# A change to a kernel

A Trainium2 kernel in raw Bass. Each change is traced through the code before it is run; then its result is given, and at the end why.

## The inputs

From the reference program:

~~~python
D_MODEL = 2048
BATCH = 1
SEQ = 256
DEPTH = 1
HEAD_DIM = 128
MIX_WIDTH = D_MODEL
A_HEADS = MIX_WIDTH // (2 * HEAD_DIM)
B_HEADS = MIX_WIDTH // (2 * HEAD_DIM)
A_WIDTH = A_HEADS * HEAD_DIM
B_WIDTH = B_HEADS * HEAD_DIM
DIFF_DIM = HEAD_DIM // 2
IN_WIDTH = 3 * A_WIDTH + 3 * B_WIDTH
DILATED_CONFIGS = ((128, 1), (512, 4), (2048, 16))
ROPE_THETA = 500000.0
ROPE_FRACTION = 4
D_FF = ((-(-8 * D_MODEL // 3) + 255) // 256) * 256
Q_BLOCK = 128
RMS_EPS = 1e-6
SUBLN_EPS = 1e-5
NEG_INF = -1e30
FOX_HEADS = 8
FOX_HD = 128
FOX_WIDTH = FOX_HEADS * FOX_HD
MLSTM_HEADS = 4
MLSTM_DQK = 128
MLSTM_DV = 256
MLSTM_QK_WIDTH = MLSTM_HEADS * MLSTM_DQK
MLSTM_V_WIDTH = MLSTM_HEADS * MLSTM_DV
MLSTM_CHUNK = 64
D_FF_2 = 5632
CONV_W = 3
EPS = 1e-6
OFF_FQ = 0
OFF_FK = OFF_FQ + FOX_WIDTH
OFF_FV = OFF_FK + FOX_WIDTH
OFF_FF = OFF_FV + FOX_WIDTH
OFF_MQ = OFF_FF + FOX_HEADS
OFF_MK = OFF_MQ + MLSTM_QK_WIDTH
OFF_MV = OFF_MK + MLSTM_QK_WIDTH
OFF_MO = OFF_MV + MLSTM_V_WIDTH
def setup_inputs(seed=0):
    out = dict(first_inputs(seed))
    for name, value in second_inputs(seed + 1).items():
        if name != "x":
            out[name + "_2"] = value
    return out
def setup_inputs(seed=0):
    import zlib
    import numpy as np
    out = dict(_drawn_inputs(seed))
    spreads = {}
    factors = {'lambda_qk': 8.0,
     'subln': 3.917,
     'norm_ffn': 3.302,
     'q_norm_g_2': 4.08,
     'k_norm_g_2': 3.201,
     'm_i_bias_2': 64.0,
     'conv_b_2': 4.135}
    for name, (base, spread) in spreads.items():
        noise = np.random.default_rng([zlib.crc32(name.encode()), seed]).standard_normal(out[name].shape)
        drawn = base * np.exp(spread * noise) if base else spread * noise
        out[name] = __import__('jax').numpy.asarray(drawn.astype(out[name].dtype))
    for name, factor in factors.items():
        out[name] = (out[name] * factor).astype(out[name].dtype)
    return out
~~~

## The kernel

This version passes the check below. Parts that the changes do not touch are left out, as marked.

~~~python
from contextlib import ExitStack
import math
import concourse.bass as bass
from concourse import mybir
F32 = mybir.dt.float32
F32R = mybir.dt.float32r
ALU = mybir.AluOpType
ACT = mybir.ActivationFunctionType
X = mybir.AxisListType.X
P = 128
D = 2048
S = 256
NT = S // P
KT = D // P
HEADS = 8
M_HEADS = 4
M_DV = 256
HALF = HEADS * P
FF = 5632
# ... lines 20 to 24 left out
UK = 2
W = 512
NS = 4
# ... lines 28 to 35 left out
NG = HEADS + 2 * M_HEADS
G_ATTN, G_FFN, G_FINAL, G_NORM1, G_NORM2 = (KT * j for j in range(5))
G_SUBLN, G_Q, G_K, G_M = 5 * KT, 5 * KT + 1, 5 * KT + 2, 5 * KT + 3
N_GAIN = G_M + 2 * M_HEADS
CONV_T = 2 * FF // P
def plan():
    phases, unit, by_act, by_dve = {}, 0, 0, 0
    def add(name, units, act, dve):
# ... lines 44 to 66 stand in the diff
HEAD_STEPS = (0, 1, 4, 5, 8)
LAST_DIL_STEPS = (1, 2, 4, 5, 7)
MLSTM_STEPS = (1, 3, 7, 8, 12)
FOX_M_STEPS, FOX_A_STEPS = (2, 3, 6, 7, 9), (2, 3, 5, 6, 7)
N_SPLIT = PH["out_b"][0] + NS
N_CONST = 5 + NS
N_SMALL = 21
X_BEHIND = (0, 2, 3)
START_BANKS = (4, 5, 6, 7, 2, 3, 4, 5)
FREE = 3
def at(i, c, step):
    return c if i is None else i * step + c
class Head:
    def __init__(self, i, first, per):
        self.i, self.first, self.per = i, first, per
    def num(self, scale=1, c=0):
# ... lines 83 to 91 left out
        self.qk_T = one("qk_T")
# ... lines 93 to 105 left out
        self.ms = one("ms")
        self.rstd = one("rstd")
# ... lines 108 to 111 left out
def two_blocks(nc, a, out):
    ctx = ExitStack()
    with ctx:
        def sb(name, shape, dt=F32):
            return ctx.enter_context(nc.sbuf_tensor(name, [P, *shape], dt))
        def sem(name):
            return ctx.enter_context(nc.semaphore(name))
        x = sb("x", [NT, D])
        xT_hi, xT_lo = sb("xT_hi", [KT * S], F32R), sb("xT_lo", [KT * S], F32R)
        yT_hi, yT_lo = sb("yT_hi", [KT * S], F32R), sb("yT_lo", [KT * S], F32R)
        raw = [sb(f"raw{j}", [UK, W]) for j in range(NS)]
        w_hi = [sb(f"w_hi{j}", [UK, W], F32R) for j in range(NS)]
        w_lo = [sb(f"w_lo{j}", [UK, W], F32R) for j in range(NS)]
        z1, z2 = sb("z1", [NT, C3]), sb("z2", [NT, C3])
        ident, tri, ones = sb("ident", [P]), sb("tri", [P]), sb("ones", [P])
# ... lines 127 to 132 left out
        conv = sb("conv", [4 * CONV_T])
# ... lines 134 to 141 left out
        prob = sb("prob", [NT * 2 * S])
# ... lines 143 to 145 left out
        junk = sb("junk", [W])
        neg_max, top = sb("neg_max", [NT, 2]), sb("top", [NT])
        den, rden = sb("den", [2, NT]), sb("rden", [2, NT])
        coef, floor = sb("coef", [NT]), sb("floor", [NT])
        head_ss, head_ms, head_rstd = sb("head_ss", [4]), sb("head_ms", [4]), sb("head_rstd", [4])
        eps_diff, eps_mlstm, eps_fox = (sb(n, [4]) for n in ("eps_diff", "eps_mlstm", "eps_fox"))
        part_ss = sb("part_ss", [NT, 4])
# ... lines 153 to 159 stand in the diff
        gates_T = y[0:NG, 0, :]
        h_norm = prob[:, 2 * S:4 * S].rearrange("p (t n) -> p t n", t=NT)
# ... lines 162 to 176 stand in the diff
        fresh = [z2f[:, 2 * D + g * NT * W:2 * D + (g + 1) * NT * W].rearrange("p (t n) -> p t n", t=NT) for g in range(2)]
        merged = z1f[:, 0:NT * D].rearrange("p (t n) -> p t n", t=NT)
        gm_buf = z1f[:, NT * D:NT * (D + W)].rearrange("p (t n) -> p t n", t=NT)
        ga_buf = [[z2[:, 0, 0:W], z2[:, 1, 0:W]], [z2[:, 0, HALF:HALF + W], z2[:, 0, 2 * HALF:2 * HALF + W]],
                  [z1f[:, NT * (D + W):][:, t * W:(t + 1) * W] for t in range(NT)], [gm_buf[:, t, :] for t in range(NT)]]
        conv_rows = z2f[0:CONV_T, 0:4 * P].rearrange("p (j c) -> p j c", j=4)
        lam_in = z2f[:, 4 * P:6 * P].rearrange("p (j c) -> p j c", j=4)
        lam_prod = z2f[:, 6 * P:7 * P].rearrange("p (j c) -> p j c", j=2)
        gain_rows = z2f[:, 7 * P:9 * P].rearrange("p (j c) -> p j c", j=2)
        sq_out0, sq_out1 = (v[:, D:3 * D].rearrange("p (t n) -> p t n", t=NT) for v in (z2f, z1f))
        raw_landed = [sem(f"raw_landed{j}") for j in range(NS)]
        hi_ready, lo_ready = sem("hi_ready"), sem("lo_ready")
        slot_used = sem("slot_used")
        by_act, by_dve = sem("evac_by_act"), sem("evac_by_dve")
        x_landed = [sem(f"x_landed{j}") for j in range(4)]
        rows_landed, ident_landed = sem("rows_landed"), sem("ident_landed")
        small_landed, gate_w_landed, final_landed = sem("small_landed"), sem("gate_w_landed"), sem("final_landed")
        const_set = sem("const_set")
        rows_T, gain_ready, gain_step = sem("rows_T"), sem("gain_ready"), sem("gain_step")
        kt_T, kt_hi, kt_lo = sem("kt_T"), sem("kt_hi"), sem("kt_lo")
        x_sq, part_sq, ss_ready = sem("x_sq"), sem("part_sq"), sem("ss_ready")
# ... lines 198 to 208 stand in the diff
        cum_done, cum_read, decay_ready = sem("cum_done"), sem("cum_read"), sem("decay_ready")
        diag_ready, decay_bc, den_part, floor_ready = sem("diag_ready"), sem("decay_bc"), sem("den_part"), sem("floor_ready")
        norm_step, gates_copied = sem("norm_step"), sem("gates_copied")
        x2_ready, warm = sem("x2_ready"), sem("warm")
        stored = sem("stored")
        hb = HeadSems(sem, "diff", ("masked", "raw_max"))
        ha = HeadSems(sem, "dil", ("raw_max", "coef", "mixed", "sq", "ms", "rstd"))
        hm = HeadSems(sem, "mlstm", ("rope",))
        hf = HeadSems(sem, "fox", ("rope", "row_max", "coef", "mixed"))
        block = ctx.enter_context(nc.Block())
        ds = bass.ds
        def rows(w, k0=0, k1=None):
            r = w[k0:w.shape[0] if k1 is None else k1].rearrange("(u k p) n -> u p k n", k=UK, p=P)
            return [r[j] for j in range(r.shape[0])]
        def nothing(u):
            pass
        def multiplied(name, i, units, step):
            return slot_used, at(i, NS + PH[name][0] + units, step)
        def evac_free(sem_, name, col, i, g):
            return sem_, at(i, FREE + PH[name][col] + 2 * g - 2, 4)
        BY_ACT, BY_DVE = 1, 2
        SUMMED = {base: PH[name][BY_DVE] for base, name in ((KT, "out_a"), (2 * KT, "ffn1_down2"), (4 * KT, "out2"))}
        CAUSAL_COLS = ((0, 0, P), (1, P, S))
        @block.sync
        def _(sp):
# ... lines 234 to 243 left out
            def heads_turn(name, i, c0, behind=None):
                cols = a["w_in"][0][:, c0:c0 + C3].rearrange("(u k p) (c n) -> u k p c n", k=UK, p=P, c=3)
                n = PH[name][0]
                for g in range(2):
                    for u in range(8):
                        src = [cols[u][k][:, :, ds(at(i, g * P, 2 * P), P)] for k in range(UK)]
# ... lines 250 to 256 left out
            def stream(name, loops, parts):
                step = sum(len(units) for units, _, _ in parts)
# ... lines 259 to 295 left out
            for i in range(2):
                for j in range(8):
                    n = PH["out_b"][0] + j
                    src, c = rows(w_out, HALF, D)[j % 4], (2 * i + j // 4) * W
# ... lines 300 to 310 left out
            def ffn(name, w_gate, w_up, up0, w_down):
                f0 = 0
                for t, width in enumerate(THIRDS):
                    stream(f"{name}_up{t}", width // W, [
                        (rows(w_gate), lambda i: i * W + f0, W), (rows(w_up), lambda i: i * W + (up0 + f0), W)])
                    pairs(f"{name}_down{t}", 2, rows(w_down, f0, f0 + width), 0, W)
                    f0 += width
# ... lines 318 to 328 left out
            for g in range(4):
                cols = slice(g * W, (g + 1) * W)
                sp.wait_ge(by_dve, FREE + PH["ffn2_down2"][BY_DVE] + 2 * g + 2)
# ... lines 332 to 334 left out
        def _(pe):
            def by_token(acc, src, kt, n, k, width, first, last):
                hi, lo = src
                for t in range(NT):
                    q = slice(kt * S + t * P, kt * S + (t + 1) * P)
                    o = acc[t][:, 0:width]
                    pe.matmul(o, hi[:, q], w_hi[n % NS][:, k, 0:width], start=first, stop=False)
# ... lines 342 to 357 stand in the diff
                    pe.wait_ge(*also)
                for u in range(units):
                    n = PH[name][0] + u0 + u
                    if ready:
                        ready(u)
# ... lines 363 to 372 stand in the diff
                return lambda u: pe.wait_ge(kt_lo, base + UK * (u + 1))
            def turn_qk(s, h):
                pe.wait_ge(s.staged, h.upto())
                if s is hm:
                    pe.wait_ge(hm.y_lo, h.num(2, FREE))
                for c in range(2):
                    for t in range(NT):
                        mm = pe.transpose(ps[4][:, c * S + t * P:c * S + (t + 1) * P], stage[:, t, c, :], ident[:])
                mm.then_inc(s.qk_T, 1)
            def turn_p(s, src, blocks):
                for j, c in enumerate(blocks):
                    mm = pe.transpose(ps[4][:, j * P:(j + 1) * P], src[:, c:c + P], ident[:])
                mm.then_inc(s.p_T, 1)
            def values(s, h, z, col, width, blocks):
# ... lines 387 to 389 left out
                for t in range(NT):
                    keys = [kt for kt in range(2) if (t, kt) in blocks]
                    for kt in keys:
                        j = blocks[t, kt]
                        mm = pe.matmul(ps[7][:, t * width:(t + 1) * width], pT[:, j * P:(j + 1) * P],
                                       z[:, kt, ds(col, width)], start=kt == keys[0], stop=kt == keys[-1])
                mm.then_inc(s.pv, 1)
            def turn_y(s, h, bank, c0, tiles):
                pe.wait_ge(s.y, h.upto(2))
                for e in range(tiles):
                    for t in range(NT):
                        c = c0 + e * S + t * P
                        mm = pe.transpose(bank[:, c:c + P], y[:, t, e * P:(e + 1) * P], ident[:])
# ... lines 403 to 407 left out
            def start_T(j):
                for c in range(2):
                    for t in range(NT):
                        kt = 2 * j + c
                        mm = pe.transpose(ps[START_BANKS[j]][:, c * S + t * P:c * S + (t + 1) * P], x[:, t, kt * P:(kt + 1) * P], ident[:])
# ... lines 413 to 484 left out
                def behind(u):
                    diff_head(u + 6, Head(i, -2, 2))
                    diff_head(u - 2, Head(i, -1, 2))
                    diff_head(u - 10, Head(i, 0, 2))
                heads_turn("in_b", i, behind)
            def behind(u):
                diff_head(u + 6, Head(0, 6, 0))
                diff_head(u - 2, Head(0, 7, 0))
                dil_head(u - 10, Head(0, 0, 0))
            heads_turn("in_a", 0, behind)
            with pe.Fori(1, 4) as i:
                def behind(u):
                    dil_head(u + 6, Head(i, -2, 2))
                    dil_head(u - 2, Head(i, -1, 2))
                    dil_head(u - 10, Head(i, 0, 2))
                heads_turn("in_a", i, behind)
            def behind(u):
                dil_head(u + 6, Head(0, 6, 0))
                dil_head(u, Head(0, 7, 0), LAST_DIL_STEPS)
# ... lines 504 to 547 left out
                    def up_turn(i, behind):
                        for g in range(2):
                            group(up, i, 16, g, 8, xT, 0, evac_free(by_dve, up, BY_DVE, i, g), ready=tiles_ready(KT), behind=behind)
                    def behind(u):
                        if u == 1 and t == 0:
                            turn_x(3, KT)
                    up_turn(0, behind)
                    with pe.Fori(1, n_fg) as i:
                        def behind(u):
                            if u == 1:
                                turn_act(up, fg0 - 1, i)
                        up_turn(i, behind)
                    def first(u):
                        if u == 1:
                            pe.wait_ge(by_dve, FREE + PH[down][BY_DVE])
                            turn_act(up, fg0 - 1, n_fg)
                    def act_ready(u):
                        pe.wait_ge(tok_lo, FREE + 2 * (fg0 + u // 2 + 1))
# ... lines 566 to 575 left out
            def behind(u):
                if u == 1:
                    turn_x(3, 2 * KT)
# ... lines 579 to 601 left out
            def behind(u):
                if u == 0:
                    gates()
                if u == 3:
                    gates_back()
                if u == 8:
                    cumulate()
# ... lines 609 to 611 left out
            with pe.Fori(0, 4) as i:
                h = Head(i, 0, 1)
                def behind(u):
# ... lines 615 to 622 left out
                    if u == u_scores:
                        pe.wait_ge(hm.qkT, h.upto(2))
                        for t, c, n in CAUSAL_COLS:
                            mm = pe.matmul(ps[6][:, c:c + n], qkT[:, 0, t * P:(t + 1) * P], qkT[:, 1, 0:n], start=True, stop=True)
# ... lines 627 to 636 left out
            def fox_head(u, h, at_units):
# ... lines 638 to 640 left out
                if u == u_scores:
                    pe.wait_ge(hf.qkT, h.upto(2))
                    pe.wait_ge(diag_ready, h.upto(2, 2 * M_HEADS + 2))
                    for t, c, n in CAUSAL_COLS:
                        pe.matmul(ps[6][:, c:c + n], qkT[:, 0, t * P:(t + 1) * P], qkT[:, 1, 0:n], start=True, stop=False)
                        for kt in range(t + 1):
                            mm = pe.matmul(ps[6][:, c + kt * P:c + (kt + 1) * P], ones[:], diag[:, kt, :],
# ... lines 648 to 656 left out
            pe.wait_ge(hm.y_lo, FREE + 2 * M_HEADS)
            with pe.Fori(0, 4) as i:
                def behind(u):
                    fox_head(u, Head(i, 0, 1), FOX_M_STEPS)
                group("gate_m", i, 12, 0, 8, xT, 0, (by_act, at(i, FREE + PH["gate_m"][BY_ACT] - 2, 2)), behind=behind,
                      also=(hf.y_lo, Head(i, 0, 1).num(1, FREE)))
                group("gate_m", i, 12, 1, 4, yT, HEADS, (by_dve, at(i, FREE + PH["gate_m"][BY_DVE], 2)), behind=behind, u0=8)
            pe.wait_ge(by_act, FREE + PH["gate_a"][BY_ACT])
            with pe.Fori(0, 2) as i:
                def behind(u):
                    for g in range(2):
                        fox_head(u - 8 * g, Head(i, M_HEADS + g, 2), FOX_A_STEPS)
                for g in range(2):
                    group("gate_a", i, 16, g, 8, xT, 0, evac_free(by_act, "gate_a", BY_ACT, i, g), behind=behind,
                          also=(by_dve, FREE + PH["gate_a"][BY_DVE]) if g else None)
            pe.wait_ge(by_act, FREE + PH["proj_a"][BY_ACT] - 2)
            merge = 3 * KT, (fresh_ready, 0)
# ... lines 674 to 707 stand in the diff
            def split(n, i, step, width=W):
                loads = UK if n < N_SPLIT else 1
                before = 0 if n < N_SPLIT else (UK - 1) * N_SPLIT // NS
                act.wait_ge(raw_landed[n % NS], at(i, 16 * (loads * (n // NS + 1) + before), 16 * loads * step // NS))
                act.wait_ge(slot_used, at(i, n + 1, step))
                nc.scalar.activation(w_hi[n % NS][:, :, 0:width], raw[n % NS][:, :, 0:width], ACT.Copy).then_inc(hi_ready, 1)
            def turn(name, i, units, behind=nothing, width=W, ahead=True):
                for u in range(units):
                    if ahead or u + NS < units:
                        split(PH[name][0] + NS + u, i, units, width if u + NS < units else W)
                    behind(u)
# ... lines 719 to 721 left out
            def start_tile(kt):
# ... lines 723 to 725 left out
                nc.scalar.activation(xT_hi[:, kt * S:(kt + 1) * S], ps[START_BANKS[kt // 2]][:, kt % 2 * S:(kt % 2 + 1) * S],
                                     ACT.Copy, scale=gain[:, G_ATTN + kt:G_ATTN + kt + 1]).then_inc(kt_hi, 1)
# ... lines 728 to 733 left out
            def evac(name, i, g, dst, col, width, scale, func=ACT.Copy, step=16):
                act.wait_ge(*multiplied(name, i, 8 * (g + 1), step))
                for t in range(NT):
                    o = dst[t] if isinstance(dst, list) else dst[:, t, ds(col, width)]
                    nc.scalar.activation(o, pair[g][t][:, 0:width], func,
                                         scale=scale[:, t:t + 1]).then_inc(by_act, 1)
# ... lines 740 to 746 left out
            def squares(s, h, width, scale):
                act.wait_ge(s.rden, h.upto())
                act.wait_ge(s.pv, h.upto())
                for t in range(NT):
                    nc.scalar.activation(junk[:, t * width:(t + 1) * width], ps[7][:, t * width:(t + 1) * width], ACT.Square,
                                         scale=scale[:, t:t + 1], accum_out=head_ss[:, t:t + 1]).then_inc(s.sq, 1)
# ... lines 753 to 806 left out
                def behind(u):
                    diff_head(u + 6, Head(i, -2, 2))
                    diff_head(u - 2, Head(i, -1, 2))
                    diff_head(u - 10, Head(i, 0, 2))
                    heads_out(u, "in_b", i, z1)
                turn("in_b", i, 16, behind, WH)
            act.wait_ge(gain_ready, 3)
            def behind(u):
                diff_head(u + 6, Head(0, 6, 0))
                diff_head(u - 2, Head(0, 7, 0))
                dil_head(u - 10, Head(0, 0, 0))
                heads_out(u, "in_a", 0, z2)
            turn("in_a", 0, 16, behind, WH)
            with act.Fori(1, 4) as i:
                def behind(u):
                    dil_head(u + 6, Head(i, -2, 2))
                    dil_head(u - 2, Head(i, -1, 2))
                    dil_head(u - 10, Head(i, 0, 2))
                    heads_out(u, "in_a", i, z2)
                turn("in_a", i, 16, behind, WH)
            def behind(u):
                dil_head(u + 6, Head(0, 6, 0))
                dil_head(u, Head(0, 7, 0), LAST_DIL_STEPS)
# ... lines 830 to 866 left out
                    def hi_part(fg, i):
                        act.wait_ge(tok_T, at(i, fg + 1, 1))
                        for b in range(2):
                            nc.scalar.activation(yT_hi[:, ds(at(i, (2 * b - 4) * S, 4 * S), 2 * S)], ps[4 + b][:], ACT.Copy).then_inc(tok_hi, 1)
                    def behind(u):
                        if u == 1 and t == 0:
                            x_hi(3, KT, xT_hi, G_FFN)
                        if u == 8:
                            gate_tanh(0)
                    turn(up, 0, 16, behind)
                    with act.Fori(1, n_fg) as i:
                        def behind(u):
                            if u == 2:
                                hi_part(fg0 - 1, i)
                            if u == 8:
                                gate_tanh(i)
                        turn(up, i, 16, behind)
                    def first(u):
                        if u == 2:
                            hi_part(fg0 - 1, n_fg)
# ... lines 887 to 933 left out
            with act.Fori(0, 4) as i:
                h = Head(i, 0, 1)
                def behind(u):
# ... lines 937 to 939 left out
                    if u == 4:
# ... lines 941 to 943 left out
                        for t in range(NT):
                            nc.scalar.activation(floor[:, t:t + 1], f_sum[:, t, ds(h.num(1, HEADS + M_HEADS), 1)], ACT.Exp, scale=-1.0,
                                                 bias=neg_max[:, 0, t:t + 1]).then_inc(floor_ready, 1)
# ... lines 947 to 975 left out
            with act.Fori(0, 4) as i:
                def behind(u):
                    fox_head(u, Head(i, 0, 1), FOX_M_STEPS)
                    if u == 7:
                        act.wait_ge(by_dve, at(i, FREE + PH["gate_m"][BY_DVE], 2))
                        evac("gate_m", i, 0, gm_buf, 0, W, half_rstd2, ACT.Tanh, 12)
                turn("gate_m", i, 12, behind)
            act.wait_ge(by_dve, FREE + PH["gate_a"][BY_DVE])
            for i in range(2):
                def behind(u):
                    for g in range(2):
                        fox_head(u - 8 * g, Head(i, M_HEADS + g, 2), FOX_A_STEPS)
                        if u == 8 * g + 7:
                            evac("gate_a", i, g, ga_buf[2 * i + g], 0, W, half_rstd2, ACT.Tanh)
                turn("gate_a", i, 16, behind)
            residual("proj_a", 4, 3 * KT, xT_hi, None)
            def behind(u):
                if u == 1:
                    x_hi(3, 3 * KT, xT_hi, None)
            residual("out2", 8, 4 * KT, yT_hi, G_NORM2, 2, also=behind)
            def ffn2():
# ... lines 997 to 1021 stand in the diff
                        own(u, 0)
# ... lines 1023 to 1035 stand in the diff
            ffn2()
        @block.vector
        def _(dve):
            v = nc.vector
            def f32(t):
                return t.bitcast(F32)
            def split(n, i, step, width=W):
# ... lines 1043 to 1051 stand in the diff
            dve.wait_ge(rows_T, 1)
            v.tensor_copy(gain[:, 0:KT], ps[0][:, 0:KT]).then_inc(gain_ready, 1)
            dve.wait_ge(gain_ready, 1)
            def start_tiles(u):
                for kt in (2 * u, 2 * u + 1):
                    dve.wait_ge(kt_hi, 2 * u + 2)
                    c = slice(kt * S, (kt + 1) * S)
                    v.scalar_tensor_tensor(xT_lo[:, c], ps[START_BANKS[kt // 2]][:, kt % 2 * S:(kt % 2 + 1) * S],
                                           gain[:, G_ATTN + kt:G_ATTN + kt + 1], f32(xT_hi[:, c]), ALU.mult, ALU.subtract).then_inc(kt_lo, 1)
            for u in range(NS):
                start_tiles(u)
                split(u, None, 0, WH)
            def parameters():
# ... lines 1065 to 1069 left out
                v.tensor_copy(conv[:], ps[5][:, 0:4 * CONV_T]).then_inc(gain_ready, 1)
# ... lines 1071 to 1144 left out
                def behind(u):
                    diff_head(u + 6, Head(i, -2, 2))
                    diff_head(u - 2, Head(i, -1, 2))
                    diff_head(u - 10, Head(i, 0, 2))
                turn("in_b", i, 16, behind, WH)
            def behind(u):
                diff_head(u + 6, Head(0, 6, 0))
                diff_head(u - 2, Head(0, 7, 0))
                dil_head(u - 10, Head(0, 0, 0))
            turn("in_a", 0, 16, behind, WH)
            with dve.Fori(1, 4) as i:
                def behind(u):
                    dil_head(u + 6, Head(i, -2, 2))
                    dil_head(u - 2, Head(i, -1, 2))
                    dil_head(u - 10, Head(i, 0, 2))
# ... lines 1160 to 1166 left out
                def behind(u):
                    if i == 0:
                        dil_head(u + 6, Head(0, 6, 0))
                        dil_head(u, Head(0, 7, 0), LAST_DIL_STEPS)
                    for g in range(2):
                        if u == 4 * g + 3:
                            add_in_place("out_b", i, g, 4)
# ... lines 1174 to 1231 left out
                    def behind(u):
                        if u == 1 and t == 0:
                            x_lo(3, KT, xT_hi, xT_lo, G_FFN)
                            sum_squares(0)
                        own(u, 0)
                    turn(up, 0, 16, behind)
                    with dve.Fori(1, n_fg) as i:
                        def behind(u):
                            if u == 2:
                                lo_part(fg0 - 1, i)
                            own(u, i)
                        turn(up, i, 16, behind)
                    def first(u):
                        if u == 2:
                            lo_part(fg0 - 1, n_fg)
                        if u == 0 and t == 0:
                            dve.wait_ge(x_kept, FREE + 4)
# ... lines 1249 to 1252 left out
                            def behind(u):
                                if i == 0:
                                    first(u)
                                for g in range(2):
                                    if u == (g + 1) * units - 1:
                                        add_in_place(down, i, g, units)
# ... lines 1259 to 1292 left out
            def behind(u):
                if u == 4:
                    gates_bias()
                if u == 6:
                    log_sigmoid()
                if u == 8:
                    decays()
# ... lines 1300 to 1370 left out
            with dve.Fori(0, 4) as i:
                def behind(u):
                    fox_head(u, Head(i, 0, 1), FOX_M_STEPS)
                    if u == 11:
                        dve.wait_ge(*multiplied("gate_m", i, 12, 12))
                        dve.wait_ge(by_act, at(i, FREE + PH["gate_m"][BY_ACT] + 2, 2))
                        for t in range(NT):
                            v.scalar_tensor_tensor(merged[:, t, ds(i * W, W)], gm_buf[:, t, :], 1.0, pair[1][t][:], ALU.add, ALU.mult).then_inc(by_dve, 1)
                turn("gate_m", i, 12, behind)
            with dve.Fori(0, 2) as i:
                def behind(u):
                    for g in range(2):
                        fox_head(u - 8 * g, Head(i, M_HEADS + g, 2), FOX_A_STEPS)
                turn("gate_a", i, 16, behind)
            def merge_a(q):
                i, g = q // 2, q % 2
                dve.wait_ge(by_act, FREE + PH["gate_a"][BY_ACT] + 2 * q + 2)
                dve.wait_ge(*multiplied("proj_a", i, 4 * (g + 1), 8))
                for t in range(NT):
                    v.scalar_tensor_tensor(fresh[g][:, t, :], ga_buf[q][t], 1.0, pair[g][t][:], ALU.add, ALU.mult).then_inc(by_dve, 1)
                for t in range(NT):
                    dve.wait_ge(by_dve, FREE + PH["proj_a"][BY_DVE] + 2 * q + t + 1)
                    v.tensor_tensor(fresh[g][:, t, :], fresh[g][:, t, :], merged[:, t, q * W:(q + 1) * W], ALU.add).then_inc(fresh_ready, 1)
            residual("proj_a", 4, 3 * KT, xT_hi, xT_lo, None, merge_a)
            def behind(u):
# ... lines 1396 to 1481 stand in the diff
                        turn(down, i, 2 * units, behind, ahead=t < 2 or i == 0)
                    fg0 += n_fg
            ffn2()
        @block.gpsimd
        def _(pool):
            g_ = nc.gpsimd
            g_.memset(ones[:], 1.0).then_inc(const_set, 1)
            g_.memset(minus_half[:], -0.5).then_inc(const_set, 1)
            for dst, eps in ((eps_diff, P * SUBLN_EPS), (eps_mlstm, M_DV * RMS_EPS), (eps_fox, P * RMS_EPS)):
                g_.memset(dst[:], eps).then_inc(const_set, 1)
            for j in range(NS):
# ... lines 1493 to 1499 stand in the diff
            def factor(n, dst):
                g_.tensor_scalar(ms[:], ss[:], 1.0 / D, RMS_EPS, ALU.mult, ALU.add).then_inc(ms_ready, 1)
                pool.wait_ge(ms_ready, n)
                return g_.tensor_tensor(dst[:], ms[:], minus_half[:, 0:NT], ALU.pow)
            pool.wait_ge(x_sq, 2)
            factor(1, rstd).then_inc(rstd_ready, 1)
            def rope_head(s, h, phase, z, table, heads4, rot):
                half = rot // 2
                pool.wait_ge(by_act, h.num(2, FREE + PH[phase][BY_ACT] + 2))
                pool.wait_ge(s.qk_T, h.num(1, FREE))
                g_.tensor_copy(stage[:].rearrange("p t c n -> p t (c n)"), z[:, :, ds(h.num(WH), 2 * P)]).then_inc(s.rope, 1)
# ... lines 1511 to 1515 left out
                g_.tensor_tensor(w[:, :, 0:half], r[:, :, half:rot], table[:, 1, :, 0:half], ALU.mult).then_inc(s.rope, 1)
                g_.tensor_tensor(w[:, :, half:rot], r[:, :, 0:half], table[:, 1, :, half:rot], ALU.mult).then_inc(s.rope, 1)
# ... lines 1518 to 1591 left out
        both = [np.concatenate([c, c], 1), np.concatenate([-s, s], 1)]
# ... lines 1593 to 1615 left out
~~~

## The check

Each version is built for the chip and then run in the instruction-level simulator with its race detector on. The run must end, and the outputs must be finite and agree with the reference within bounds. A version can fail by a data race, a semaphore race, a deadlock, NaN or inf, wrong values, a read of memory that it has not written, or a refusal by the build. The simulator fills memory that was never written with NaN and refuses most reads of bytes that still belong to an earlier tile.

## Change 1, to the kernel above

~~~diff
--- before.py
+++ after.py
@@ -44,23 +44,23 @@
         nonlocal unit, by_act, by_dve
         phases[name] = (unit, by_act, by_dve)
         unit, by_act, by_dve = unit + units, by_act + act, by_dve + dve
-    def ffn(name):
+    def ffn(name, by):
         for t, width in enumerate(THIRDS):
             n = width // W
-            add(f"{name}_up{t}", 16 * n, 0, 4 * n)
+            add(f"{name}_up{t}", 16 * n, 4 * n if by == "act" else 0, 4 * n if by == "dve" else 0)
             add(f"{name}_down{t}", 4 * (width // (UK * P)), 0, 8)
     add("in_b", 64, 16, 0)
     add("in_a", 64, 16, 0)
     add("out_b", 16, 0, 8)
     add("out_a", 16, 0, 8)
-    ffn("ffn1")
+    ffn("ffn1", "dve")
     add("in_m", 48, 12, 0)
     add("in_f", 64, 16, 0)
     add("gate_m", 48, 8, 8)
     add("gate_a", 32, 8, 0)
     add("proj_a", 16, 0, 8)
     add("out2", 32, 0, 8)
-    ffn("ffn2")
+    ffn("ffn2", "act")
     add("end", 0, 0, 0)
     return phases
 PH = plan()
@@ -153,7 +153,6 @@
         ss, ms = sb("ss", [NT]), sb("ms", [NT])
         rstd, rstd_n, rstd2, half_rstd2 = sb("rstd", [NT]), sb("rstd_n", [NT]), sb("rstd2", [NT]), sb("half_rstd2", [NT])
         half_r, half_r_sq = sb("half_r", [NT]), sb("half_r_sq", [NT])
-        r_bc = prob[:, 0:S]
         diag = sb("diag", [NT, P])
         gz, lf, f_sum = sb("gz", [NT, NG]), sb("lf", [NT, NG]), sb("f_sum", [NT, NG])
         gt, a_gate = sb("gt", [NT, NG]), sb("a_gate", [NT, M_HEADS])
@@ -162,15 +161,13 @@
         ps = [ctx.enter_context(nc.psum_tensor(f"ps{j}", [P, W], F32)) for j in range(8)]
         pair = (ps[0:2], ps[2:4])
         z1f, z2f = (z[:, :, :].rearrange("p t n -> p (t n)") for z in (z1, z2))
-        PAD = 2
         def tiles4(v, n):
             return v.rearrange("p (f s) -> p f s", f=4, s=n)
-        gate_u = tiles4(z1f[:, 0:4 * (S + PAD)], S + PAD)
-        up_u = tiles4(z1f[:, 4 * (S + PAD):8 * (S + PAD)], S + PAD)
-        gate_z = tiles4(z1f[:, 8 * (S + PAD):8 * (S + PAD) + 4 * S], S)
+        gate_z = tiles4(z1f[:, 2 * NT * W:3 * NT * W], S)
         up_z = tiles4(z2f[:, 0:4 * S], S)
         tanh_z = tiles4(z2f[:, 4 * S:8 * S], S)
-        tok_gate = z1f[:, 8 * (S + PAD):8 * (S + PAD) + NT * W].rearrange("p (t n) -> p t n", t=NT)
+        tok_gate = z1f[:, 2 * NT * W:3 * NT * W].rearrange("p (t n) -> p t n", t=NT)
+        tok_u = [z1f[:, g * NT * W:(g + 1) * NT * W].rearrange("p (t n) -> p t n", t=NT) for g in range(2)]
         tok_act = z2f[:, 0:NT * W].rearrange("p (t n) -> p t n", t=NT)
         tok_tanh = z2f[:, NT * W:2 * NT * W].rearrange("p (t n) -> p t n", t=NT)
         gain_final_bc = z2f[:, 8 * S:8 * S + D]
@@ -198,11 +195,11 @@
         ms_ready, rstd_ready, norm1_step = sem("ms_ready"), sem("rstd_ready"), sem("norm1_step")
         x_kept, fresh_ready = sem("x_kept"), sem("fresh_ready")
         lam_step, lam_exp, lam_ready = sem("lam_step"), sem("lam_exp"), sem("lam_ready")
-        r_diag, r_bc_T, r_bc_ready = sem("r_diag"), sem("r_bc_T"), sem("r_bc_ready")
+        tok_u_T = [sem("tok_gate_T"), sem("tok_up_T")]
         ffn_scale, tok_tanh_ready, tok_T, tok_hi, tok_lo = (sem(n) for n in (
             "ffn_scale", "tok_tanh_ready", "tok_T", "tok_hi", "tok_lo"))
         tanh_ready, silu_step, act_hi, act_lo = sem("tanh_ready"), sem("silu_step"), sem("act_hi"), sem("act_lo")
-        conv_start, conv_step, pad_set = sem("conv_start"), sem("conv_step"), sem("pad_set")
+        conv_start, conv_step = sem("conv_start"), sem("conv_step")
         gate_hi, gate_lo = sem("gate_hi"), sem("gate_lo")
         gates_done, gates_evac, gates_step, gates_act, log_f = (sem(n) for n in (
             "gates_done", "gates_evac", "gates_step", "gates_act", "log_f"))
@@ -342,16 +339,7 @@
                     pe.matmul(o, hi[:, q], w_lo[n % NS][:, k, 0:width], start=False, stop=False)
                     mm = pe.matmul(o, lo[:, q], w_hi[n % NS][:, k, 0:width], start=False, stop=last)
                 return mm
-            def by_feature(acc, src, kt, n, k, first, last):
-                hi, lo = (v[:, kt * S:(kt + 1) * S] for v in src)
-                for f in range(4):
-                    c = slice(f * P, (f + 1) * P)
-                    o = acc[f // 2][:, (f % 2) * S:(f % 2 + 1) * S]
-                    pe.matmul(o, w_hi[n % NS][:, k, c], hi, start=first and f % 2 == 0, stop=False)
-                    pe.matmul(o, w_hi[n % NS][:, k, c], lo, start=False, stop=False)
-                    mm = pe.matmul(o, w_lo[n % NS][:, k, c], hi, start=False, stop=last and f % 2 == 1)
-                return mm
-            def group(name, i, step, g, units, src, kt0, free, width=W, feature=False, ready=None, behind=nothing, u0=None, also=None):
+            def group(name, i, step, g, units, src, kt0, free, width=W, ready=None, behind=nothing, u0=None, also=None):
                 u0 = g * units if u0 is None else u0
                 pe.wait_ge(*free)
                 if also:
@@ -363,10 +351,7 @@
                     pe.wait_ge(lo_ready, at(i, NS + n + 1, step))
                     for k in range(UK):
                         j = u * UK + k
-                        if feature:
-                            mm = by_feature(pair[g], src, kt0 + j, n, k, j == 0, j == units * UK - 1)
-                        else:
-                            mm = by_token(pair[g], src, kt0 + j, n, k, width, j == 0, j == units * UK - 1)
+                        mm = by_token(pair[g], src, kt0 + j, n, k, width, j == 0, j == units * UK - 1)
                     mm.then_inc(slot_used, 1)
                     behind(u0 + u)
             def tiles_ready(base):
@@ -674,34 +659,44 @@
             residual("proj_a", 4, yT, 0, *merge, ready=lambda u: pe.wait_ge(hf.y_lo, FREE + UK * (u + 1)),
                      also=(by_act, FREE + PH["proj_a"][BY_ACT]))
             residual("out2", 8, xT, 0, 4 * KT, last=merge, ready=tiles_ready(3 * KT))
-            def broadcast_rstd():
-                pe.wait_ge(r_diag, 2)
-                for t in range(NT):
-                    mm = pe.matmul(ps[4][:, t * P:(t + 1) * P], ones[:], diag[:, t, :], start=True, stop=True)
-                mm.then_inc(r_bc_T, 1)
+            def turn_u(g, fg, i):
+                pe.wait_ge(by_act, at(i, FREE + PH["ffn2_up0"][BY_ACT] + 4 * fg + 2 * g + 2, 4))
+                pe.wait_ge(act_lo, at(i, FREE + 4 * fg, 4))
+                for f in range(4):
+                    for t in range(NT):
+                        mm = pe.transpose(ps[4 + 2 * g + f // 2][:, f % 2 * S + t * P:f % 2 * S + (t + 1) * P],
+                                          tok_u[g][:, t, f * P:(f + 1) * P], ident[:])
+                mm.then_inc(tok_u_T[g], 1)
             def ffn2():
                 fg0 = 0
                 for t, width in enumerate(THIRDS):
                     up, down, n_fg, units = f"ffn2_up{t}", f"ffn2_down{t}", width // W, width // (UK * P)
-                    def up_turn(i, behind=nothing):
+                    def up_turn(i, behind):
                         for g in range(2):
-                            group(up, i, 16, g, 8, yT, 0, evac_free(by_dve, up, BY_DVE, i, g), feature=True,
-                                  ready=tiles_ready(4 * KT), behind=behind)
+                            group(up, i, 16, g, 8, yT, 0, evac_free(by_act, up, BY_ACT, i, g), ready=tiles_ready(4 * KT), behind=behind)
                     def behind(u):
-                        if u == 1:
+                        if u == 1 and t == 0:
                             turn_x(3, 4 * KT)
-                        if u == 4:
-                            broadcast_rstd()
-                    if t == 0:
-                        up_turn(0, behind)
-                    with pe.Fori(1 if t == 0 else 0, n_fg) as i:
-                        up_turn(i)
-                    def act_ready(u, f=fg0):
-                        pe.wait_ge(act_lo, f + u // 2 + 1)
+                        if u == 8:
+                            turn_u(0, fg0, 0)
+                    up_turn(0, behind)
+                    with pe.Fori(1, n_fg) as i:
+                        def behind(u):
+                            if u == 0:
+                                turn_u(1, fg0 - 1, i)
+                            if u == 8:
+                                turn_u(0, fg0, i)
+                        up_turn(i, behind)
+                    def first(u):
+                        if u == 0:
+                            turn_u(1, fg0 + n_fg - 1, 0)
+                    def act_ready(u):
+                        pe.wait_ge(act_lo, FREE + 4 * fg0 + UK * (u + 1))
+                    for i in range(2):
+                        for g in range(2):
+                            group(down, i, 2 * units, g, units, xT, 0, evac_free(by_dve, down, BY_DVE, i, g), ready=act_ready,
+                                  behind=first if i == 0 else nothing)
                     fg0 += n_fg
-                    with pe.Fori(0, 2) as i:
-                        for g in range(2):
-                            group(down, i, 2 * units, g, units, xT, 0, evac_free(by_dve, down, BY_DVE, i, g), ready=act_ready)
             ffn2()
         @block.scalar
         def _(act):
@@ -997,25 +992,36 @@
                 fg0 = 0
                 for t, width in enumerate(THIRDS):
                     up, down, n_fg, units = f"ffn2_up{t}", f"ffn2_down{t}", width // W, width // (UK * P)
+                    def scaled(i, g):
+                        act.wait_ge(rstd_ready, 5)
+                        evac(up, i, g, tok_u[g], 0, W, rstd)
+                    def first_tap(i, g, z):
+                        act.wait_ge(tok_u_T[g], at(i, fg0 + 1, 1))
+                        for f in range(4):
+                            col = at(i, 4 * fg0 + f + g * (CONV_T // 2), 4)
+                            nc.scalar.activation(z[:, f, :], ps[4 + 2 * g + f // 2][:, f % 2 * S:(f % 2 + 1) * S], ACT.Identity,
+                                                 scale=conv[:, ds(col + 2 * CONV_T, 1)], bias=conv[:, ds(col + 3 * CONV_T, 1)]).then_inc(conv_start, 1)
                     def gate_tanh(i):
                         act.wait_ge(conv_step, at(i, 16 * fg0 + 8, 16))
                         nc.scalar.activation(tanh_z, gate_z, ACT.Tanh, scale=0.5).then_inc(tanh_ready, 1)
-                    def first_tap(i, g, u, z):
-                        act.wait_ge(by_dve, at(i, FREE + PH[up][BY_DVE] + 2 * g + 2, 4))
-                        for f in range(4):
-                            col = at(i, 4 * fg0 + f + g * (CONV_T // 2), 4)
-                            nc.scalar.activation(z[:, f, :], u[:, f, PAD:PAD + S], ACT.Identity, scale=conv[:, ds(col + 2 * CONV_T, 1)],
-                                                 bias=conv[:, ds(col + 3 * CONV_T, 1)]).then_inc(conv_start, 1)
-                    def hi_part(i):
-                        act.wait_ge(silu_step, at(i, 2 * (fg0 + 1), 2))
-                        nc.scalar.activation(tiles4(xT_hi[:, ds(at(i, 0, 4 * S), 4 * S)], S), up_z, ACT.Copy, scale=0.5).then_inc(act_hi, 1)
+                    def hi_part(i, half):
+                        for f in (2 * half, 2 * half + 1):
+                            act.wait_ge(silu_step, at(i, 5 * fg0 + 2 + f, 5))
+                            nc.scalar.activation(xT_hi[:, ds(at(i, f * S, 4 * S), S)], up_z[:, f, :], ACT.Copy, scale=0.5).then_inc(act_hi, 1)
                     def own(u, i):
                         if u == 7:
-                            first_tap(i, 0, gate_u, gate_z)
-                        if u == 10:
+                            scaled(i, 0)
+                        if u == 9:
+                            first_tap(i, 0, gate_z)
+                        if u == 11:
                             gate_tanh(i)
                         if u == 15:
-                            first_tap(i, 1, up_u, up_z)
+                            scaled(i, 1)
+                    def late(u, i):
+                        if u == 1:
+                            first_tap(i, 1, up_z)
+                        if u in (2, 3):
+                            hi_part(i, u - 2)
                     def behind(u):
                         if u == 1 and t == 0:
                             x_hi(3, 4 * KT, yT_hi, G_NORM2)
@@ -1023,13 +1029,11 @@
                     turn(up, 0, 16, behind)
                     with act.Fori(1, n_fg) as i:
                         def behind(u):
-                            if u == 0:
-                                hi_part(i - 1)
+                            late(u, i - 1)
                             own(u, i)
                         turn(up, i, 16, behind)
                     def behind(u):
-                        if u == 0:
-                            hi_part(n_fg - 1)
+                        late(u, n_fg - 1)
                     for i in range(2):
                         turn(down, i, 2 * units, behind if i == 0 else nothing, ahead=t < 2 or i == 0)
                     fg0 += n_fg
@@ -1043,9 +1047,8 @@
                 dve.wait_ge(hi_ready, at(i, n + 1, step))
                 v.tensor_tensor(w_lo[n % NS][:, :, 0:width], raw[n % NS][:, :, 0:width], f32(w_hi[n % NS][:, :, 0:width]),
                                 ALU.subtract).then_inc(lo_ready, 1)
-            def turn(name, i, units, behind=nothing, width=W, ahead=True, before=nothing):
+            def turn(name, i, units, behind=nothing, width=W, ahead=True):
                 for u in range(units):
-                    before(u)
                     if ahead or u + NS < units:
                         split(PH[name][0] + NS + u, i, units, width if u + NS < units else W)
                     behind(u)
@@ -1396,86 +1399,71 @@
                 if u == 1:
                     x_lo(3, 3 * KT, xT_hi, xT_lo, None)
             residual("out2", 8, 4 * KT, yT_hi, yT_lo, G_NORM2, lambda q: add_fresh("out2", q, 8, 2), also=behind)
-            for u in (gate_u, up_u):
-                v.memset(u[:, :, 0:PAD], 0.0).then_inc(pad_set, 1)
-            dve.wait_ge(pad_set, 2)
             def ffn2():
-                r_both = r_bc.unsqueeze(1).to_broadcast([P, 2, S])
-                def rstd_diag():
-                    dve.wait_ge(rstd_ready, 5)
-                    for t in range(NT):
-                        v.tensor_scalar(diag[:, t, :], ident[:], rstd[:, t:t + 1], None, ALU.mult).then_inc(r_diag, 1)
-                def copy_r():
-                    dve.wait_ge(r_bc_T, 1)
-                    v.tensor_copy(r_bc, ps[4][:, 0:S]).then_inc(r_bc_ready, 1)
-                    dve.wait_ge(r_bc_ready, 1)
                 fg0 = 0
                 for t, width in enumerate(THIRDS):
                     up, down, n_fg, units = f"ffn2_up{t}", f"ffn2_down{t}", width // W, width // (UK * P)
-                    def scaled(i, g, dst):
-                        dve.wait_ge(*multiplied(up, i, 8 * (g + 1), 16))
-                        for b in range(2):
-                            v.tensor_tensor(dst[:, 2 * b:2 * b + 2, PAD:PAD + S], pair[g][b][:].rearrange("p (f s) -> p f s", f=2), r_both,
-                                            ALU.mult).then_inc(by_dve, 1)
-                    def convolve(i, g, u, z, j):
-                        tap = 2 - j
-                        for f in range(4):
-                            if j == 1:
-                                dve.wait_ge(conv_start, at(i, 8 * fg0 + 4 * g + f + 1, 8))
-                            else:
-                                dve.wait_ge(conv_step, at(i, 16 * fg0 + 8 * g + f + 1, 16))
-                            w = conv[:, ds(at(i, 4 * fg0 + f + g * (CONV_T // 2) + tap * CONV_T, 4), 1)]
-                            v.scalar_tensor_tensor(z[:, f, :], u[:, f, tap:tap + S], w, z[:, f, :], ALU.mult, ALU.add).then_inc(conv_step, 1)
+                    def tap(i, g, z, f, j, after):
+                        dve.wait_ge(*after)
+                        w = conv[:, ds(at(i, 4 * fg0 + f + g * (CONV_T // 2) + (2 - j) * CONV_T, 4), 1)]
+                        c0 = f % 2 * S
+                        v.scalar_tensor_tensor(z[:, f, j:S], ps[4 + 2 * g + f // 2][:, c0:c0 + S - j], w, z[:, f, j:S],
+                                               ALU.mult, ALU.add).then_inc(conv_step, 1)
+                    def started(i, g, f):
+                        return conv_start, at(i, 8 * fg0 + 4 * g + f // 2 * 2 + 2, 8)
+                    def stepped(i, n):
+                        return conv_step, at(i, 16 * fg0 + n, 16)
                     def silu(i):
                         dve.wait_ge(tanh_ready, at(i, fg0 + 1, 1))
                         v.scalar_tensor_tensor(gate_z, tanh_z, 1.0, gate_z, ALU.add, ALU.mult).then_inc(silu_step, 1)
-                        dve.wait_ge(silu_step, at(i, 2 * fg0 + 1, 2))
-                    def act_lo_part(i):
-                        dve.wait_ge(act_hi, at(i, fg0 + 1, 1))
-                        c = ds(at(i, 0, 4 * S), 4 * S)
-                        v.scalar_tensor_tensor(tiles4(xT_lo[:, c], S), up_z, 0.5, tiles4(f32(xT_hi[:, c]), S), ALU.mult, ALU.subtract).then_inc(act_lo, 1)
-                    def product(i):
-                        dve.wait_ge(conv_step, at(i, 16 * fg0 + 16, 16))
-                        v.tensor_tensor(up_z, up_z, gate_z, ALU.mult).then_inc(silu_step, 1)
-                    def before(u, i):
-                        if u == 15:
-                            scaled(i, 1, up_u)
+                    def up_half(i, half):
+                        fs = (2 * half, 2 * half + 1)
+                        done = 8 + 4 * half
+                        for f in fs:
+                            tap(i, 1, up_z, f, 1, started(i, 1, f))
+                        for f in fs:
+                            tap(i, 1, up_z, f, 2, stepped(i, done + f % 2 + 1))
+                        dve.wait_ge(silu_step, at(i, 5 * fg0 + 1, 5))
+                        for f in fs:
+                            dve.wait_ge(*stepped(i, done + 2 + f % 2 + 1))
+                            v.tensor_tensor(up_z[:, f, :], up_z[:, f, :], gate_z[:, f, :], ALU.mult).then_inc(silu_step, 1)
+                    def act_lo_part(i, half):
+                        for f in (2 * half, 2 * half + 1):
+                            dve.wait_ge(act_hi, at(i, 4 * fg0 + f + 1, 4))
+                            c = ds(at(i, f * S, 4 * S), S)
+                            v.scalar_tensor_tensor(xT_lo[:, c], up_z[:, f, :], 0.5, f32(xT_hi[:, c]), ALU.mult, ALU.subtract).then_inc(act_lo, 1)
                     def own(u, i):
-                        if u == 7:
-                            scaled(i, 0, gate_u)
-                        if u == 8:
-                            convolve(i, 0, gate_u, gate_z, 1)
                         if u == 9:
-                            convolve(i, 0, gate_u, gate_z, 2)
+                            for f in range(4):
+                                tap(i, 0, gate_z, f, 1, started(i, 0, f))
+                        if u == 10:
+                            for f in range(4):
+                                tap(i, 0, gate_z, f, 2, stepped(i, f + 1))
                         if u == 12:
                             silu(i)
-                        if u == 15:
-                            convolve(i, 1, up_u, up_z, 1)
-                            convolve(i, 1, up_u, up_z, 2)
-                            product(i)
+                    def late(u, i):
+                        if u in (1, 2):
+                            up_half(i, u - 1)
+                        if u in (2, 3):
+                            act_lo_part(i, u - 2)
                     def behind(u):
                         if t == 0:
                             if u == 1:
                                 x_lo(3, 4 * KT, yT_hi, yT_lo, G_NORM2)
                                 sum_squares(2)
-                            if u == 3:
-                                rstd_diag()
-                            if u == 5:
-                                copy_r()
                         own(u, 0)
-                    turn(up, 0, 16, behind, before=lambda u: before(u, 0))
+                    turn(up, 0, 16, behind)
                     with dve.Fori(1, n_fg) as i:
                         def behind(u):
-                            if u == 0:
-                                act_lo_part(i - 1)
+                            late(u, i - 1)
                             own(u, i)
-                        turn(up, i, 16, behind, before=lambda u: before(u, i))
+                        turn(up, i, 16, behind)
                     for i in range(2):
                         def behind(u):
-                            if u == 0 and i == 0:
-                                act_lo_part(n_fg - 1)
-                                if t == 0:
-                                    dve.wait_ge(x_kept, FREE + 12)
+                            if i == 0:
+                                late(u, n_fg - 1)
+                            if u == 0 and i == 0 and t == 0:
+                                dve.wait_ge(x_kept, FREE + 12)
                             for g in range(2):
                                 if u == (g + 1) * units - 1:
                                     add_in_place(down, i, g, units)
@@ -1493,7 +1481,7 @@
                 g_.memset(raw[j][:, :, WH:W], 0.0).then_inc(const_set, 1)
             pool.sem_inc(lo_ready, NS)
             pool.sem_inc(slot_used, NS)
-            for s in (by_act, by_dve, tok_lo, part_sq, x_kept, *(h.qk_T for h in (hb, ha, hm, hf)), *(h.ms for h in (hb, hm, hf)),
+            for s in (by_act, by_dve, tok_lo, act_lo, part_sq, x_kept, *(h.qk_T for h in (hb, ha, hm, hf)), *(h.ms for h in (hb, hm, hf)),
                       *(h.y_lo for h in (hb, ha, hm, hf))):
                 pool.sem_inc(s, FREE)
             pool.wait_ge(const_set, N_CONST)
~~~

### Trace

1. The hunks, in order.
- `plan`: ffn2 up phases count 4 per group on `by_act`, none on `by_dve`.
- `r_bc`, `PAD`, `gate_u` and `up_u` go. `gate_z` and `tok_gate` move to `z1f[2048:3072]`; new `tok_u[g]` is `z1f[1024g:1024(g+1)]`.
- Semaphores: `tok_u_T[0..1]` are added; `r_diag`, `r_bc_T`, `r_bc_ready` and `pad_set` go.
- PE: `by_feature` goes; `turn_u` transposes `tok_u[g]` into banks 4+2g and 5+2g; up groups wait on `by_act`; the down loop is unrolled; `act_ready` is recounted.
- ACT: `scaled` evacuates `pair[g]`; `first_tap` reads banks 4 to 7; `hi_part` goes per tile.
- DVE: `before`, the memsets, `rstd_diag` and `copy_r` go; `tap` reads PSUM; `up_half` and `act_lo_part` go per tile.
- Pool: `act_lo` starts at `FREE` = 3.

2. Shapes. `THIRDS` is left out. 5632/512 gives 11 groups over three thirds, and `xT_hi` holds 16 tiles, at most 4 groups, so `n_fg` is 3 or 4 and `units` 6 or 8.

3. Values. The old tap was `u[:, f, tap:tap + S]` with two zero columns and `tap = 2 - j`, so z[s] gained w[2−j]·u[s−j]. The new tap adds w[2−j]·`ps[c0:c0 + S - j]` into `z[:, f, j:S]`, the same sum with the zero terms dropped. `turn_u` puts feature tile f, token tile t at column `f % 2 * S + t * P` of bank `4 + 2 * g + f // 2`, where `first_tap` and `tap` read. `evac` scales by `rstd[:, t:t + 1]` per token, behind `rstd_ready` 5, the wait that `rstd_diag` carried. The arithmetic agrees.

4. Legality. `tap` has one PSUM tensor input, the limit that the Trainium skill, PSUM — Partial Sum Buffer, sets for VectorE. All operands are fp32, so an offset of 1 or 2 elements stays aligned. The transposes read fp32 SBUF and write 128 columns inside one bank. The semaphore count falls by two.

5. Counts per global group G.
- `by_act`, with B = 3 + `PH["ffn2_up0"][BY_ACT]`: `scaled` reaches B+4G+2, then B+4G+4. `turn_u` waits `4 * fg + 2 * g + 2`. Down phases add 0, so G runs on across thirds; G=10, g=1 waits B+44 and gets it.
- `tok_u_T[1]`: `turn_u(1, fg0 - 1, i)` leaves fg0+i, and `late(u, i - 1)` waits (i−1)+fg0+1. In the down turn both are fg0+n_fg.
- `conv_start`: gate 8G+1..4, up 8G+5..8. `started` gives +2, +2, +4, +4, then +6, +6, +8, +8.
- `conv_step`: gate 1..4, then 5..8 behind `stepped(i, f + 1)`. Half 0 has `done` = 8: taps 9, 10, second taps wait 9, 10 and give 11, 12, products wait 11, 12. Half 1 repeats with 13..16.
- `silu_step`: silu 5G+1, products 5G+2..5; `hi_part` waits `2 + f`. `act_hi` gives 4G+f+1, as `act_lo_part` waits.
- `act_ready(u)` waits 3+4·fg0+2(u+1), which is tiles 2u and 2u+1.
Each semaphore has one incrementing engine after the pool's early `FREE`. The first increment of `act_lo` by DVE follows from `turn_u`, whose first wait of 3 only the pool can meet.

6. Can two engines meet in banks 4 to 7? ACT reads bank 4 for f=0,1, and DVE's f=0 waits for count +2, both reads. Bank 5 waits +4. PE rewrites a bank only after `act_lo` ≥ 3+4G (7 for G=1, 43 for G=10). That count descends through `act_hi`, `silu_step` and `conv_step` from all 16 taps of G−1. For G=0 the earlier user is `turn_x`, whose body is left out, but `tiles_ready(4 * KT)` at u=7 waits for all 16 `kt_lo` before u=8. No overlap arises.

7. SBUF reuse. `tok_u[0]` is rewritten at ACT u=7, after the wait on `tok_u_T[0]` at u=9 of the previous turn. `tok_u[1]` is rewritten at u=15, after the wait at u=1. `gate_z` and `up_z` are rewritten by `first_tap`, behind `turn_u` and its `act_lo` wait. `tanh_z` follows `conv_step` 16G+8, itself downstream of silu(G−1). The first `tok_u` write lands on `merged`, long consumed before `rstd_ready` 5. `gate_z` and `tok_gate` overlapped `sq_out1` from 2064 and now from 2048; for `gate_z` the same `rstd_ready` wait precedes the write, and the writers of `tok_gate` are left out. `xT_hi` is rewritten downstream of a `turn_u` issued after the previous down matmuls, which complete in program order.

8. Deadlock in the down turn? ACT's step u needs unit u multiplied (`slot_used` ≥ n+1). With `n_fg` = 3, the last group feeds units 4 and 5. Its half 0 comes from ACT u=2 and DVE u=2, its half 1 from u=3, which need only units 0 to 3, fed by groups 0 and 1 and already done. With 4 groups the margin is wider. `turn_u(1, …)` at u=0 needs `scaled` at u=15 of the previous turn, which needs only those 16 units. No cycle forms.

9. `pair` from ACT to the down groups. `evac_free(by_dve, down, …)` no longer counts the up evacuations. `pair[0]` is covered by the `by_act` wait in `turn_u(0, …)` at u=8, and `pair[1]` by `first` at u=0, which precedes group g=1.

10. `pair` from DVE to the first up turn. The old `evac_free(by_dve, up, …)` covered the reads by `add_in_place`; the new wait on `by_act` does not. What else orders them? The first matmul waits `lo_ready` ≥ NS+n+1, the DVE split of that unit. For the first up unit this split is issued at u = 2·units−4 of down turn 1, which is 12 for `units` = 8 and 8 for 6. `add_in_place(down, 1, 0)` is issued at u = 7 or 5, so five or three splits follow it, the awaited one last. For `pair[1]` the add is at the last u, and unit 8 of up needs the split at u=4, five splits later. The Trainium skill, PSUM — Partial Sum Buffer, calls the VectorE queue strict FIFO and has attached increments fire on completion. The Trainium skill, VectorE: DVE Perf Modes, warns of stale data between consecutive ops, and says that one intervening op removes it. The hazard here is a read finished several ops earlier, so the `lo_ready` wait orders it, indirectly. After out2, `pair[1]` also follows `turn_x(3, …)` and the full `kt_lo`; the `residual` bodies that place the `pair[0]` read are left out.

11. Weighing. Counts, values, banks and liveness close on printed lines, apart from the left-out ones named in steps 2, 6 and 7. The riskiest access is the first up matmul into `pair[0]` after DVE's last read, which lost its direct `by_dve` wait. It now rests on `pe.wait_ge(lo_ready, at(i, NS + n + 1, step))` and the in-order DVE queue. If that order is not credited, a PSUM data race would come first. The forecast is a pass.

Verdict before the run: it passes the check (chance of passing: 68 in 100).

### Result

The version passed the check. It also gave the right result on a Trainium2 chip.

## Why change 1 passed

A near version failed with a data race:

~~~text
PsumBankConflict: PSUM bank conflict (core 0): DVE READ(ps4) and the earlier Activation READ(ps4) both use PSUM bank 4, partitions 0-31, and nothing orders them: the earlier instruction is Activation instruction #1170 and engine DVE is only synchronized with Activation instructions through #1169.
Prior Instruction I-15307 : ACT Activation out=[dt.float32@z1_set+2304:[[6144, 128], [1, 256]]] in=[dt.float32@ps4_set+256:[[512, 128], [1, 256]], dt.float32@conv_set+265:[[352, 128], [1, 1]], dt.float32@conv_set+177:[[352, 128], [1, 1]], 0] func=ActivationFunctionType.Identity  update:S[conv_start]++1
[cut]
~~~

From that version to this one:

~~~diff
--- before.py
+++ after.py
@@ -1411,5 +1411,5 @@
                                                ALU.mult, ALU.add).then_inc(conv_step, 1)
                     def started(i, g, f):
-                        return conv_start, at(i, 8 * fg0 + 4 * g + f + 1, 8)
+                        return conv_start, at(i, 8 * fg0 + 4 * g + f // 2 * 2 + 2, 8)
                     def stepped(i, n):
                         return conv_step, at(i, 16 * fg0 + n, 16)
~~~

The tightest place is banks 4 to 7, now read by both ScalarE (`first_tap`) and VectorE (`tap`). Tiles f=0,1 share bank `4 + 2 * g`, and f=2,3 share the next bank.

The rule stands on the PSUM page cited in step 4: two engines on one bank × quadrant collide, reads against reads included, even on disjoint columns. `started` obeys it with `f // 2 * 2 + 2`. The gate taps wait for `conv_start` +2, +2, +4, +4 and the up taps for +6, +6, +8, +8, so both ScalarE reads of a bank finish before VectorE enters it.

The near version waited `f + 1`, per tile. In its message I-15307 reads `ps4_set+256` and writes `z1_set+2304` (2048+256), with `conv_set+177` (2·88+1) and `conv_set+265` (3·88+1): `first_tap` for group 0, gate, f=1. The DVE instruction is not printed; it is likely `tap` f=0, released at count 1, hence synchronized through #1169 but not #1170. The near version on a chip: not run.

TensorE rewrites these banks only behind the `act_lo` wait in `turn_u`, 3+4G, downstream of the previous group's 16 taps.

The trace in hindsight. Step 6 decided it, on the `conv_start` counts of step 5: DVE's f=0 tap waits for both ScalarE reads of bank 4, where the near version waited for the first read only. Step 11 ranked `pair[0]` as riskiest instead of this wait. The run settles that doubt from step 10: the detector accepted the order through `lo_ready` after the direct `by_dve` wait went, and the chip result was right. Resting on left-out lines: step 2 (`THIRDS`), step 6 for group 0 (`turn_x`), step 7 (`merged` consumed before `rstd_ready` 5, writers of `tok_gate`) and step 10 (`residual` bodies); the run raised no fault there.

To carry over. When a change makes ScalarE and VectorE both read tiles packed into one PSUM bank, check that the second engine's wait counts every read of that bank by the first engine, not only the read of its own tile.
